# A change to a kernel

A Trainium2 kernel in Tile. Each change is traced through the code before it is run; then its result is given, and at the end why.

## The inputs

From the reference program:

~~~python
D_MODEL = 1024
BATCH = 1
SEQ = 2048
DEPTH = 1
GRID_W = 64
CTX_LEN = 256
HEAD_DIM = 64
ATTN_WIDTH = D_MODEL // 2
N_Q_HEADS = ATTN_WIDTH // HEAD_DIM
N_KV_HEADS = N_Q_HEADS // 4
Q_PER_KV = N_Q_HEADS // N_KV_HEADS
KV_WIDTH = N_KV_HEADS * HEAD_DIM
WINDOW = 128
BLOCK = 128
ROPE_BASE = 10000.0
RWKV_WIDTH = D_MODEL // 2
RWKV_HEAD_DIM = 64
RWKV_HEADS = RWKV_WIDTH // RWKV_HEAD_DIM
DECAY_LORA = 32
ICLR_LORA = 32
GATE_LORA = 96
RWKV_IN_WIDTH = 3 * RWKV_WIDTH + DECAY_LORA + ICLR_LORA + GATE_LORA
SHORT_CONV = 3
N_BRANCHES = 2
IN_WIDTH = ATTN_WIDTH + 2 * KV_WIDTH + RWKV_IN_WIDTH + N_BRANCHES * D_MODEL
D_FF = 4 * D_MODEL
N_MOD = 6
NORM_EPS = 1e-6
LNX_EPS = 1e-5 * RWKV_HEAD_DIM
IN_SPLITS = [ATTN_WIDTH, ATTN_WIDTH + KV_WIDTH, ATTN_WIDTH + 2 * KV_WIDTH,
             ATTN_WIDTH + 2 * KV_WIDTH + RWKV_IN_WIDTH]
kernel_name = "hybrid_gqa_rwkv7_dit_block"
_drawn_inputs = setup_inputs
def setup_inputs(seed: int = 0) -> dict:
    key = jax.random.key(seed)
    ks = iter(jax.random.split(key, 32))
    def nrm(shape, s):
        return jax.random.normal(next(ks), shape, jnp.float32) * s
    D = D_MODEL
    L = DEPTH
    conv_base = jnp.asarray([0.25, 1.0, 0.25], jnp.float32)[None, :, None]
    return {
        "x": nrm((BATCH, SEQ, D), 1.0),
        "c": nrm((BATCH, D), 1.0),
        "ctx": nrm((BATCH, CTX_LEN, D), 1.0),
        "c_ctx": nrm((D,), 1.0),
        "w_ada": nrm((L, D, N_MOD * D), 0.5 * D ** -0.5),
        "b_ada": nrm((L, N_MOD * D), 0.02),
        "norm1_g": 1.0 + nrm((L, D), 0.05),
        "w_in": nrm((L, D, IN_WIDTH), D ** -0.5),
        "sink": nrm((L, N_Q_HEADS), 0.5),
        "conv_w": conv_base + nrm((L, SHORT_CONV, RWKV_IN_WIDTH), 0.05),
        "decay_w0": nrm((L, 2, RWKV_WIDTH), 0.5),
        "decay_w2": nrm((L, 2, DECAY_LORA, RWKV_WIDTH), DECAY_LORA ** -0.5),
        "iclr_a0": nrm((L, 2, RWKV_WIDTH), 0.5),
        "iclr_a2": nrm((L, 2, ICLR_LORA, RWKV_WIDTH), ICLR_LORA ** -0.5),
        "gate_g2": nrm((L, GATE_LORA, RWKV_WIDTH), GATE_LORA ** -0.5),
        "k_k": 1.0 + nrm((L, RWKV_WIDTH), 0.1),
        "k_a": 1.0 + nrm((L, RWKV_WIDTH), 0.1),
        "r_k": nrm((L, RWKV_HEADS, RWKV_HEAD_DIM), 0.1),
        "lnx_w": 1.0 + nrm((L, RWKV_WIDTH), 0.05),
        "lnx_b": nrm((L, RWKV_WIDTH), 0.02),
        "w_branch_attn": nrm((L, ATTN_WIDTH, D), ATTN_WIDTH ** -0.5),
        "w_branch_rwkv": nrm((L, RWKV_WIDTH, D), RWKV_WIDTH ** -0.5),
        "w_out": nrm((L, D, D), D ** -0.5),
        "norm2_g": 1.0 + nrm((L, D), 0.05),
        "w_mlp_up": nrm((L, D, D_FF), D ** -0.5),
        "w_mlp_down": nrm((L, D_FF, D), D_FF ** -0.5),
        "norm_f_g": 1.0 + nrm((D,), 0.05),
    }
def setup_inputs(seed=0):
    import zlib
    import numpy as np
    out = dict(_drawn_inputs(seed))
    spreads = {}
    factors = {'ctx': 5.159,
     'norm1_g': 3.713,
     'sink': 8.0,
     'decay_w0': 3.491,
     'decay_w2': 3.727,
     'k_k': 200.0,
     'k_a': 3.036,
     'lnx_w': 64.0,
     'lnx_b': 200.0,
     'norm2_g': 8.0}
    for name, (base, spread) in spreads.items():
        noise = np.random.default_rng([zlib.crc32(name.encode()), seed]).standard_normal(out[name].shape)
        drawn = base * np.exp(spread * noise) if base else spread * noise
        out[name] = jnp.asarray(drawn.astype(out[name].dtype))
    for name, factor in factors.items():
        out[name] = (out[name] * factor).astype(out[name].dtype)
    return out
~~~

## The kernel

This version passes the check below. Parts that the changes do not touch are left out, as marked.

~~~python
from contextlib import ExitStack
import concourse.bass as bass
import concourse.tile as tile
from concourse import mybir
from concourse._compat import with_exitstack
F32 = mybir.dt.float32
F32R = mybir.dt.float32r
BF16 = mybir.dt.bfloat16
AF = mybir.ActivationFunctionType
ALU = mybir.AluOpType
AX = mybir.AxisListType
PSUM = bass.MemoryType.PSUM
DRAM = bass.MemoryType.DRAM
P = 128
D = 1024
KC = D // P
SEQ = 2048
CTX = 256
T = CTX + SEQ
H = 8
NP = 4
C = 64
NCH = T // C
W = 256
NW = T // W
CW = W // C
# ... lines 27 to 33 left out
GL8R, GBL = 1024, 256
THIRDS = (((0, 256), (256, 512)), ((1280, 384), (768, 512)), ((1664, 384), (2048, 256)))
@with_exitstack
def tile_hybrid_block(ctx: ExitStack, tc: tile.TileContext, io: dict, out: bass.AP, dbg=None, stop=99):
    nc = tc.nc
    act, dve, pool, pe, sp = nc.scalar, nc.vector, nc.gpsimd, nc.tensor, nc.sync
    dram = ctx.enter_context(tc.tile_pool(name="dram", bufs=1, space=DRAM))
    u_d = dram.tile([14, P, T], F32, name="u_d")
    q_d = dram.tile([NP, P, SEQ], F32, name="q_d")
    k_d = dram.tile([P, T], F32, name="k_d")
    g_d = dram.tile([16, P, SEQ], F32, name="g_d")
    h_d = dram.tile([P, KC, GL8R], F32, name="h_d")
    ka_d = dram.tile([2, NCH, P, NP, C], F32, name="ka_d")
    rho_d = dram.tile([2, NCH, P, NP, C], F32, name="rho_d")
    v_d = dram.tile([2, T, 2, NP, C], F32, name="v_d")
# ... lines 49 to 54 stand in the diff
    pp = const.tile([P, N_PP], F32, name="pp")
    sp.dma_start(out=pp, in_=io["pp"])
    ident = const.tile([P, P], F32, name="ident")
    sp.dma_start(out=ident, in_=io["ident"])
    expo = const.tile([P, 16], F32, name="expo")
    pool.memset(expo, -0.5)
    p12 = ExitStack()
    keep = p12.enter_context(tc.tile_pool(name="keep", bufs=1))
    cc = keep.tile([P, N_CC], F32, name="cc")
    sp.dma_start(out=cc, in_=io["cc"])
# ... lines 65 to 79 left out
    dve.tensor_scalar(out=kaa, in0=col(O_KA, 4), scalar1=-0.5, scalar2=1.0, op0=ALU.mult, op1=ALU.add)
# ... lines 81 to 85 left out
    sp.dma_start(out=cin, in_=io["cT"])
    act.activation(sil, cin, AF.Tanh, scale=0.5)
    dve.scalar_tensor_tensor(out=sil, in0=sil, scalar=1.0, in1=cin, op0=ALU.add, op1=ALU.mult)
    dve.tensor_scalar(out=sil, in0=sil, scalar1=0.5, scalar2=None, op0=ALU.mult)
    w_ada = io["w_ada"].rearrange("(k p) n -> p k n", p=P)
    silr = keep.tile([P, KC, 16, 2], F32, name="silr")
    dve.tensor_copy(silr, sil.unsqueeze(2).broadcast_to([P, KC, 16, 2]))
    def ada_rows(ps, k, wt, n):
        for q in range(4):
            pe.matmul(ps[32 * q:32 * q + 32, :n], silr[:, k], wt[:, q * n:(q + 1) * n], start=True, stop=True,
# ... lines 96 to 102 stand in the diff
        xs = []
        for t in range(t0, t0 + n, P):
            x = xpool.tile([P, D], F32, name="x")
            sp.dma_start(out=x, in_=io["ctx"][t:t + P] if t < CTX else io["x"][t - CTX:t - CTX + P])
# ... lines 107 to 113 stand in the diff
            sp.dma_start(out=wt, in_=w_ada[:, k, 0:2 * D])
            ps = adaps.tile([P, 512], F32, name="mod_ps")
            ada_rows(ps, k, wt, 512)
            if k == 0:
                dve.tensor_copy(rows, ps)
            else:
                dve.tensor_tensor(out=rows, in0=ps, in1=rows, op=ALU.add)
        ps = adaps.tile([P, 4, P], F32, name="mod_ps")
        for j in range(4):
            pe.transpose(ps[:, j], rows[:, j * P:(j + 1) * P], ident)
        for q in range(4):
            dve.tensor_tensor(out=mod1[:, q // 2, q % 2 * 4:q % 2 * 4 + 4], in0=ps[:, :, 32 * q:32 * q + 2],
                              in1=col(O_B + 4 * q, 4).unsqueeze(2).broadcast_to([P, 4, 2]), op=ALU.add)
        dve.scalar_tensor_tensor(out=mod1[:, 1], in0=mod1[:, 1], scalar=1.0,
                                 in1=col(O_G1, KC).unsqueeze(2).broadcast_to([P, KC, 2]),
# ... lines 129 to 134 stand in the diff
    def rstd_of(pl, x, tag, ss=None, sqtag=None, sqbufs=1):
        sq = pl.tile([P, D], BF16, name=f"sq_{tag}", tag=sqtag or f"sq_{tag}", bufs=sqbufs)
        if ss is None:
            ss = pl.tile([P, 1], F32, name=f"ss_{tag}")
            act.activation(sq, x, AF.Square, accum_out=ss)
        pool.tensor_scalar(out=ss, in0=ss, scalar1=1.0 / D, scalar2=1e-6, op0=ALU.mult, op1=ALU.add)
        pool.tensor_tensor(out=ss, in0=ss, in1=expo[:, 0:1], op=ALU.pow)
        return ss
    def split_w(pl, src, n, tag, hb, lb):
        lo = pl.tile([P, n], F32R, name=f"lo_{tag}", bufs=lb)
        hi = pl.tile([P, n], F32R, name=f"hi_{tag}", bufs=hb)
        return hi, lo
    def norm_block(t0, n, tag):
        hi = hpool.tile([P, KC, n], F32R, name=f"hh_{t0}", tag=f"hh{tag}")
        lo = hpool.tile([P, KC, n], F32R, name=f"hl_{t0}", tag=f"hl{tag}")
# ... lines 150 to 157 left out
        for k in range(KC):
            ps = trp.tile([P, 512], F32, name="tr")
            for i, x in enumerate(xs):
                pe.transpose(ps[:, i * P:(i + 1) * P], x[:, k * P:(k + 1) * P], ident)
            hf = epool.tile([P, 512], F32, name="hf")
            dve.tensor_scalar(out=hf[:, :n], in0=ps[:, :n], scalar1=mod1[:, 1, k, s:s + 1],
                              scalar2=mod1[:, 0, k, s:s + 1], op0=ALU.mult, op1=ALU.add)
            if CTX <= t0 < CTX + GL8R:
                sp.dma_start(out=h_d[:, k, t0 - CTX:t0 - CTX + n], in_=hf[:, :n])
            act.activation(hi[:, k, :], hf[:, :n], AF.Copy)
            pool.tensor_tensor(out=lo[:, k, :], in0=hf[:, :n], in1=hi[:, k, :].bitcast(F32), op=ALU.subtract)
        return hi, lo
    w_in = io["w_in"].rearrange("(k p) n -> p k n", p=P)
    def load_w(kind, c0, m):
        lo = wpool.tile([P, KC, P], F32R, name="w_lo")
        hi = wpool.tile([P, KC, P], F32R, name="w_hi")
        raw = wpool.tile([P, KC, P], F32, name="w_raw", bufs=2)
# ... lines 175 to 189 left out
    def rope(ps, t0, n, dst):
        l0 = t0 - CTX
        cs = epool.tile([P, 2, 512], F32, name="cs", bufs=1)
        sp.dma_start(out=cs[:, :, :n], in_=io["rope"][:, :, l0:l0 + n])
# ... lines 194 to 203 left out
    def project(blocks, hs, gs):
        for kind, g, c0, m in gs:
            wh, wl = load_w(kind, c0, m)
# ... lines 207 to 240 left out
    def constants():
        c1 = prep.tile([P, N_C1], F32, name="c1")
        sp.dma_start(out=c1, in_=io["c1"])
        lora = []
        for nm in ("decay_w2", "iclr_a2"):
            wr = prep.tile([96, 2, 512], F32R, name=f"{nm}_r")
            raw = wpool.tile([P, KC, P], F32, name="lraw", tag="w_raw", bufs=2)
            raw = raw[:96].rearrange("p (d a) n -> p d (a n)", d=2)
# ... lines 249 to 254 left out
    def conv(dst, src, g, m, tmp_tag):
        o = O_CONV + 3 * g
        n = dst.shape[-1]
        act.activation(dst, src[:, 1:1 + n], AF.Copy, scale=pp[:m, o + 1:o + 2])
        dve.scalar_tensor_tensor(out=dst, in0=src[:, 0:n], scalar=pp[:m, o:o + 1], in1=dst, op0=ALU.mult, op1=ALU.add)
        dve.scalar_tensor_tensor(out=dst, in0=src[:, 2:2 + n], scalar=pp[:m, o + 2:o + 3], in1=dst,
                                 op0=ALU.mult, op1=ALU.add)
    def halo(t0):
        lo = t0 == 0 or t0 == CTX
        hi = t0 + W == CTX or t0 + W == T
        return lo, hi
    def span(dst, t0):
        zl, zr = halo(t0)
        a, b = (1 if zl else 0), (W + 1 if zr else W + 2)
        if zl:
            pool.memset(dst[:, :, 0:1], 0.0)
        if zr:
            pool.memset(dst[:, :, W + 1:W + 2], 0.0)
        return slice(a, b), slice(t0 - 1 + a, t0 - 1 + b)
# ... lines 274 to 277 left out
    def prepare(t0):
# ... lines 279 to 281 left out
        ul = prep.tile([96, 3, W + 2], F32, name="ul")
        nl = 2 if isc else 3
        to, fr = span(ul[:, :nl], t0)
        for j in range(3):
            sp.dma_start(out=ul[32 * j:32 * j + 32, :2, to], in_=u_d[12, 0:64, fr].rearrange("(j p) t -> p j t", j=2))
        if not isc:
            sp.dma_start(out=ul[:, 2, to], in_=u_d[13, 0:96, fr])
        xw = []
        lw = prep.tile([96, W], F32, name="lw")
        for j in range(2):
            conv(lw, ul[:, j], 12 + j, 96, "lw")
            if j == 0:
                act.activation(lw, lw, AF.Tanh)
            x = prep.tile([96, W], F32R, name=f"xlr{j}")
            act.activation(x, lw, AF.Copy)
            dve.tensor_tensor(out=x[32:64], in0=lw[32:64], in1=x[32:64].bitcast(F32), op=ALU.subtract)
            xw.append(x)
        if not isc:
            sg = prep.tile([96, W], F32, name="sg")
            conv(sg, ul[:, 2], 14, 96, "sg")
            act.activation(sg, sg, AF.Tanh, scale=0.5)
            dve.tensor_scalar(out=sg, in0=sg, scalar1=0.5, scalar2=0.5, op0=ALU.mult, op1=ALU.add)
            sp.dma_start(out=sg_d[:, l0:l0 + W], in_=sg)
# ... lines 305 to 322 stand in the diff
                pe.transpose(vp[:, p].rearrange("t h c -> t (h c)"), rkv[p][:, 2, i * P:(i + 1) * P], ident)
            vt = prep.tile([P, 2, NP, C], F32, name="vt", bufs=2)
            act.activation(vt.rearrange("t h a c -> t a h c"), vp, AF.Copy)
# ... lines 326 to 339 stand in the diff
            for p in (2 * cpl, 2 * cpl + 1):
                nb = prp.tile([P, W], F32, name="nb_ps", tag="prp")
                pe.matmul(nb, c1[:H, C_SEL + p * P:C_SEL + (p + 1) * P], snt, start=True, stop=True)
                kk = prep.tile([P, W], F32, name="kk", bufs=3)
                dve.scalar_tensor_tensor(out=kk, in0=rkv[p][:, 1], scalar=hkk[:, p:p + 1], in1=nb, op0=ALU.mult,
                                         op1=ALU.mult)
                nkk.append(kk)
                kss.append(prep.tile([P, W], F32, name="ks", bufs=3))
            for d in range(2):
                o = (lambda a: a) if d == 0 else rv
                ka = prep.tile([P, CW, 2, C], F32, name="ka", bufs=2)
                rho = prep.tile([P, CW, 2, C], F32, name="rho", bufs=2)
                bk = prep.tile([P, CW, 2, 2, C], F32, name="bk", bufs=2)
                for e in range(2):
                    p = 2 * cpl + e
                    i = d * NP + p
                    r, k, v = rkv[p][:, 0], rkv[p][:, 1], rkv[p][:, 2]
                    kk, ks = nkk[e], kss[e]
                    zz = prp.tile([P, 2, W], F32, name="zz_ps", tag="prp")
                    for j in range(2):
                        pe.matmul(zz[:, j], lora[j][:, d, p * P:(p + 1) * P], xw[j], start=True, stop=True)
                    lam = prep.tile([P, W], F32, name="lam", bufs=2)
                    act.activation(ch(lam), o(ch(zz[:, 0])), AF.Tanh, scale=0.5, bias=hw0[:, i:i + 1])
                    ta = prep.tile([P, W], F32, name="ta", bufs=2)
                    act.activation(ch(ta), o(ch(zz[:, 1])), AF.Tanh, scale=0.5, bias=ha0[:, i:i + 1])
                    pool.tensor_scalar(out=lam, in0=lam, scalar1=C1, scalar2=C1, op0=ALU.mult, op1=ALU.add)
                    cum = prep.tile([P, W], F32, name="cum", bufs=2)
                    dve.tensor_tensor_scan(out=cum, data0=c1[:, C_RST:C_RST + W], data1=lam, initial=0.0,
                                           op0=ALU.mult, op1=ALU.add)
                    ep = prep.tile([P, CW, C + 1], F32, name="ep", bufs=2)
# ... lines 370 to 390 left out
                sp.dma_start(out=bk_d[d, c0:c0 + CW, :, pr, :].rearrange("c p e t -> p c e t"),
                             in_=bk.rearrange("p c e a t -> p c e (a t)"))
            if not isc:
                for e in range(2):
                    p = 2 * cpl + e
                    ks = kss[e]
                    dve.scalar_tensor_tensor(out=ks, in0=rkv[p][:, 0], scalar=col(O_RK + p), in1=ks, op0=ALU.mult,
                                             op1=ALU.mult)
                    bp = prp.tile([P, W], F32, name="bon_ps", tag="prp")
                    pe.matmul(bp, c1[:, C_BLK:C_BLK + P], ks, start=True, stop=True)
                    dve.tensor_tensor(out=bon[:, p], in0=bp, in1=rkv[p][:, 2], op=ALU.mult)
        if not isc:
            sp.dma_start(out=bon_d[:, :, l0:l0 + W].rearrange("a p t -> p a t"), in_=bon)
    ready = ((0, 1), (2, 3, 4, 5), (8, 7, 6))
    def norms(blocks):
        return [norm_block(t0, n, "a" if i == 0 else "b") for i, (t0, n) in enumerate(blocks)]
    hs = norms(THIRDS[0])
    for i, wins in enumerate(ready):
        project(THIRDS[i], hs, groups[:20])
        late = [(b, h) for b, h in zip(THIRDS[i], hs) if b[0] >= CTX + GL8R]
        if i + 1 < len(THIRDS):
            project(*zip(*late), groups[20:]) if late else None
        if i + 1 < len(THIRDS):
            hs = norms(THIRDS[i + 1])
        if i == 0:
            c1, lora = constants()
        for w in wins:
            prepare(w * W)
    project(THIRDS[-1], hs, groups[20:])
    p1.close()
    dump("u", u_d[:12]); dump("q", q_d); dump("kT", k_d); dump("vtok", vtok)
    dump("kap", ka_d); dump("rho", rho_d); dump("vv", v_d); dump("bk", bk_d); dump("bon", bon_d)
    dump("pc", pc); dump("sg", sg_d)
    if stop <= 1:
        p12.close()
        return
# ... lines 427 to 433 stand in the diff
    gtp = p2.enter_context(tc.tile_pool(name="gtp", bufs=1, space=PSUM, reuse_waits="tile"))
    oup = p2.enter_context(tc.tile_pool(name="oup", bufs=1, space=PSUM, reuse_waits="tile"))
    atp = p2.enter_context(tc.tile_pool(name="atp", bufs=2, space=PSUM, reuse_waits="tile"))
    WS = 2
    NWIN = NCH // WS
    NU = 2 * WS * NP
    NCC = CTX // C
    order = [list(range(NCH)), list(range(NCC - 1, -1, -1)) + list(range(NCH - 1, NCC - 1, -1))]
    hh = (slice(0, C), slice(C, P))
# ... lines 443 to 446 left out
    def bank(pl, name, tag):
        return pl.tile([P, 512], F32, name=name, tag=tag)
    def gram(ga, step, d):
        c = order[d][step]
        u0 = place(step, d)
        ka = rp.tile([P, NP, C], F32, name="kg")
        sp.dma_start(out=ka, in_=ka_d[d, c])
        bk = rp.tile([P, NP, P], F32, name="bkg")
        sp.dma_start(out=bk, in_=bk_d[d, c])
        g = bank(grp, "g", "gr").rearrange("p (a b) -> p a b", b=C)
        for p in range(NP):
            for r in hh:
                pe.matmul(g[r, p], bk[r, p, 0:C], ka[r, p], start=True, stop=True)
        dve.tensor_tensor(out=ga[:, u0:u0 + NP], in0=g[:, 0:NP], in1=strict, op=ALU.mult)
    def inverse(gl):
        au = rp.tile([P, 32, 32], F32, name="au", bufs=1)
        for qd in range(4):
            r = slice(qd * 32, qd * 32 + 32)
# ... lines 465 to 469 left out
        sp.dma_start(out=tn, in_=io["eye"])
# ... lines 471 to 505 left out
        for h in range(2):
            r = slice(h * C, h * C + 32)
            act.activation(st[r, :, 32:64], zp[r], AF.Copy)
# ... lines 509 to 516 left out
    def before(s):
        d, c = s.d, s.c
        s.ka = rp.tile([P, 2, NP, C], F32, name="ka", bufs=3)
        s.rho = rp.tile([P, NP, C], F32, name="rho", bufs=3)
        bk = rp.tile([P, NP, 2, C], F32, name="bks")
        src = bk_d[d, c].rearrange("p a (b t) -> p a b t", b=2)
        vs = v_d[d, c * C:(c + 1) * C]
        for h, r in enumerate(hh):
            sp.dma_start(out=s.ka[r, h], in_=ka_d[d, c, r])
        sp.dma_start(out=s.rho, in_=rho_d[d, c])
        sp.dma_start(out=bk[0:C], in_=src[0:C])
        for a in range(2):
            sp.dma_start(out=bk[C:P, :, 1 - a], in_=src[C:P, :, a])
        for h in range(2):
            sp.dma_start(out=s.w[hh[1 - h], :, h].rearrange("t u a c -> t u (a c)"),
                         in_=vs[:, h].rearrange("t a c -> t (a c)").unsqueeze(1).broadcast_to([C, 2, NP * C]))
        bh = rp.tile([P, NP, P], F32, name="bh", bufs=1)
        pool.tensor_tensor(out=bh, in0=bk.rearrange("p a b t -> p a (b t)"),
                           in1=pc[:, d, :, c:c + 1].broadcast_to([P, NP, P]), op=ALU.mult)
        tb = bank(auxp, "tb", "aux").rearrange("p (a b) -> p a b", a=NP)
        for p in range(NP):
            pe.transpose(tb[:, p], bh[:, p], ident)
        s.bt = rp.tile([P, NP, P], F32, name="bt", bufs=3)
        act.activation(s.bt, tb, AF.Copy)
        s.bm = rp.tile([P, 2, NP, C], F32, name="bm", bufs=3)
# ... lines 542 to 550 stand in the diff
        d, c, w = s.d, s.c, s.w
        xp = rp.tile([P, NP, C], F32, name="xp")
        for h, r in enumerate(hh):
            pool.tensor_tensor(out=xp[r], in0=w[r, 1, h], in1=pc[r, d, :, c:c + 1].broadcast_to([C, NP, C]), op=ALU.mult)
        cp = chp.tile([P, 2, NP, C], F32, name=f"ch{d}")
        for p in range(NP):
            for h, r in enumerate(hh):
                pe.matmul(cp[r, 0, p], s.ka[:, h, p], w[:, 1, h, p], start=True, stop=True)
        g = rp.tile([P, NP, C], F32, name="g")
        dve.tensor_copy(g, cp[:, 0])
        for p in range(NP):
            for r in hh:
                pe.matmul(cp[r, 0, p], st[r, s.u + p], g[r, p], start=True, stop=True)
        act.activation(w[0:C, 0, 0], cp[0:C, 0], AF.Copy)
        dve.tensor_copy(w[C:P, 0, 1], cp[C:P, 0])
        if nxt is not None:
            for p in range(NP):
                for h, r in enumerate(hh):
                    pe.matmul(cp[r, 0, p], s.bt[:, p, r], w[:, 0, h, p], start=True, stop=True)
            for h, r in enumerate(hh):
                dve.tensor_tensor(out=nxt.w[r, 1, h], in0=xp[r], in1=cp[r, 0], op=ALU.add)
# ... lines 572 to 574 left out
        for p in range(NP):
            for h, r in enumerate(hh):
                pe.matmul(yp[r, p], w[:, 0, h, p], s.bm[:, h, p], start=(p == 0), stop=False, skip_group_check=True)
        for p in range(NP):
            for h, r in enumerate(hh):
                pe.matmul(yp[r, p], w[r, 1, h, p], s.rho[r, p], start=False, stop=True, skip_group_check=True)
# ... lines 581 to 590 left out
        sp.dma_start(out=y_d[lc], in_=ysb)
# ... lines 592 to 597 left out
    NB = SEQ // P
    nsink = ap_.tile([P, H], F32, name="nsink")
    sinkb = ap_.tile([P, H], F32, name="sinkb")
    sp.dma_start(out=sinkb, in_=io["sink"].partition_broadcast(P))
# ... lines 602 to 607 left out
    sp.dma_start(out=am, in_=io["amask"])
# ... lines 609 to 613 left out
    HB = NB // 4
# ... lines 615 to 619 left out
    def key_span(n):
        q = n // HB * HB
        return max(q - 1, 0), min(q + HB + 1, NB)
    def load_k(at, t0, n):
        for g in range(2):
            for o in range(0, n, 512):
                m = min(512, n - o)
                raw = ap_.tile([P, 512], F32, name="kraw", tag="pT", bufs=3)
# ... lines 628 to 640 left out
    def attention(n):
# ... lines 642 to 651 left out
        lo = max(n - 1, 0)
        hi = min(n + 2, NB)
# ... lines 654 to 691 left out
        ts = ap_.tile([P, 2, NP, P], F32, name="ts", bufs=1)
# ... lines 693 to 719 left out
        sp.dma_start(out=ya_d[:, :, n * P:(n + 1) * P].rearrange("a p t -> p a t"), in_=ob)
    def ada2(m):
        rows = ap_.tile([P, 256], F32, name="ada_rows")
        for k in range(KC):
# ... lines 724 to 729 left out
            else:
                dve.tensor_tensor(out=rows, in0=ps[:, :256], in1=rows, op=ALU.add)
            yield
        ps = bank(atp, "adt", "at")
        for j in range(2):
            pe.transpose(ps[:, j * P:(j + 1) * P], rows[:, j * P:(j + 1) * P], ident)
        for j in range(2):
            dve.tensor_tensor(out=mod2[:, m, j:KC:2], in0=ps[:, j * P:(j + 1) * P:32],
                              in1=pp[:, O_B + 16 + m * KC + j:O_B + 16 + (m + 1) * KC:2], op=ALU.add)
        yield
    def load_gw(c0):
        lo = gap.tile([P, KC, P], F32R, name="gw_lo", bufs=2)
        hi = gap.tile([P, KC, P], F32R, name="gw_hi", bufs=2)
        raw = gap.tile([P, KC, P], F32, name="gw_raw", bufs=2)
        sp.dma_start(out=raw, in_=w_in[:, :, c0:c0 + P])
        act.activation(hi, raw, AF.Copy)
        pool.tensor_tensor(out=lo, in0=raw, in1=hi.bitcast(F32), op=ALU.subtract)
        return hi, lo
    def load_h(t0):
        hi = gap.tile([P, KC, GBL], F32R, name="gh")
        lo = gap.tile([P, KC, GBL], F32R, name="gl")
        for k in range(0, KC, 2):
            raw = gap.tile([P, 2, GBL], F32, name="graw", bufs=2)
            sp.dma_start(out=raw, in_=h_d[:, k:k + 2, t0:t0 + GBL])
            act.activation(hi[:, k:k + 2], raw, AF.Copy)
            pool.tensor_tensor(out=lo[:, k:k + 2], in0=raw, in1=hi[:, k:k + 2].bitcast(F32), op=ALU.subtract)
        return hi, lo
    def gate(t0, g, hi, lo):
        wh, wl = load_gw(groups[20 + g][2])
        ps = bank(gtp, "gt", "gt")
        gemm(ps, wh, wl, hi, lo, P, GBL)
# ... lines 761 to 766 stand in the diff
    cur = [open_step(0, d) for d in range(2)]
    for d in range(2):
        for h, r in enumerate(hh):
            pool.memset(cur[d].w[r, 1, h], 0.0)
        before(cur[d])
# ... lines 772 to 777 stand in the diff
                nxt = open_step(step + 1, d) if step + 1 < NCH else None
                chain(sts[w], cur[d], nxt)
                cur[d] = nxt
                if nxt is not None:
# ... lines 782 to 798 stand in the diff
    if stop <= 2:
        return
    x1_d = dram.tile([SEQ, D], F32, name="x1_d")
    h2_d = dram.tile([SEQ // P, P, KC, P], F32, name="h2_d")
    TB = 512
    dve.scalar_tensor_tensor(out=mod2[:, 2], in0=mod2[:, 2], scalar=1.0, in1=col(O_G2, KC), op0=ALU.add, op1=ALU.mult)
    late = ctx.enter_context(tc.tile_pool(name="late", bufs=1, reuse_waits="tile"))
    gate2 = late.tile([P, D], F32, name="gate2")
    p3 = ExitStack()
    mo = p3.enter_context(tc.tile_pool(name="mo", bufs=1, reuse_waits="tile"))
    mw = p3.enter_context(tc.tile_pool(name="mw", bufs=1, reuse_waits="tile"))
    mb = p3.enter_context(tc.tile_pool(name="mb", bufs=2, reuse_waits="tile"))
    mp = p3.enter_context(tc.tile_pool(name="mp", bufs=2, reuse_waits="tile"))
    mpb = p3.enter_context(tc.tile_pool(name="mpb", bufs=3, space=PSUM, reuse_waits="tile"))
    mtr = p3.enter_context(tc.tile_pool(name="mtr", bufs=2, space=PSUM, reuse_waits="tile"))
    mps = p3.enter_context(tc.tile_pool(name="mps", bufs=2, space=PSUM, reuse_waits="tile"))
    mt2 = p3.enter_context(tc.tile_pool(name="mt2", bufs=1, space=PSUM, reuse_waits="tile"))
    g2 = mb.tile([96, 512], F32, name="g2", bufs=1)
    sp.dma_start(out=g2, in_=io["gate_g2"])
# ... lines 818 to 837 stand in the diff
        yT = mp.tile([P, NP, TB], F32, name="yT", bufs=1)
        for i in range(TB // C):
            sp.dma_start(out=yT[:, :, i * C:(i + 1) * C], in_=y_d[t0 // C + i])
        yn = []
        for i in range(TB // P):
            ps = mtr.tile([P, 512], F32, name="mt")
            for p in range(NP):
                pe.transpose(ps[:, p * P:(p + 1) * P], yT[:, p, i * P:(i + 1) * P], ident)
            y3 = ps.rearrange("p (h c) -> p h c", c=C)
            s1 = mp.tile([P, 2, H], F32, name="s1")
            dve.tensor_reduce(out=s1[:, 0], in_=y3, axis=AX.X, op=ALU.add)
            dve.tensor_scalar(out=s1[:, 0], in0=s1[:, 0], scalar1=-1.0 / C, scalar2=None, op0=ALU.mult)
            yc = mp.tile([P, H, C], F32, name="yc", bufs=4)
            dve.tensor_tensor(out=yc, in0=y3, in1=s1[:, 0].unsqueeze(2).broadcast_to([P, H, C]), op=ALU.add)
            sq = mp.tile([P, H, C], F32, name="ysq", bufs=1)
            act.activation(sq, yc, AF.Square)
            dve.tensor_reduce(out=s1[:, 1], in_=sq, axis=AX.X, op=ALU.add)
            pool.tensor_scalar(out=s1[:, 1], in0=s1[:, 1], scalar1=1.0 / C, scalar2=1e-5 * C, op0=ALU.mult, op1=ALU.add)
            pool.tensor_tensor(out=s1[:, 1], in0=s1[:, 1], in1=expo[:, :H], op=ALU.pow)
            pool.tensor_tensor(out=yc, in0=yc, in1=s1[:, 1].unsqueeze(2).broadcast_to([P, H, C]), op=ALU.mult)
            yn.append(yc.rearrange("p h c -> p (h c)"))
        sgt = mp.tile([96, TB], F32, name="sgt", bufs=1)
        sp.dma_start(out=sgt, in_=sg_d[:, t0:t0 + TB])
        yh = mp.tile([P, NP, TB], F32R, name="yr_h", bufs=1)
        yl = mp.tile([P, NP, TB], F32R, name="yr_l", bufs=1)
        for p in range(NP):
            ps = mtr.tile([P, 512], F32, name="mt")
            for i in range(TB // P):
                pe.transpose(ps[:, i * P:(i + 1) * P], yn[i][:, p * P:(p + 1) * P], ident)
            yw = mp.tile([P, TB], F32, name="yw")
            act.activation(yw, ps, AF.Identity, scale=col(O_LW + p), bias=col(O_LB + p))
            bt = mp.tile([P, TB], F32, name="btile")
            sp.dma_start(out=bt, in_=bon_d[p, :, t0:t0 + TB])
            pool.tensor_tensor(out=yw, in0=yw, in1=bt, op=ALU.add)
            gp = mtr.tile([P, 512], F32, name="mt")
            pe.matmul(gp, g2[:, p * P:(p + 1) * P], sgt, start=True, stop=True)
# ... lines 874 to 886 stand in the diff
        for kh in range(2):
            ps = mt2.tile([P, 4, P], F32, name="mt2")
            hf = mw.tile([P, 4, P], F32, name="h2f", tag="wt", bufs=2)
            for k in range(4):
                pe.transpose(ps[:, k], x[:, (kh * 4 + k) * P:(kh * 4 + k + 1) * P], ident)
            for k in range(4):
                sc, bi = mod2[:, 2, kh * 4 + k:kh * 4 + k + 1], mod2[:, 1, kh * 4 + k:kh * 4 + k + 1]
                if k % 2:
                    act.activation(hf[:, k], ps[:, k], AF.Identity, scale=sc, bias=bi)
                else:
                    dve.tensor_scalar(out=hf[:, k], in0=ps[:, k], scalar1=sc, scalar2=bi, op0=ALU.mult, op1=ALU.add)
            sp.dma_start(out=h2_d[i, :, kh * 4:kh * 4 + 4], in_=hf)
    wo_h = mo.tile([P, KC, D], F32R, name="wo_h")
    wo_l = mo.tile([P, KC, D], F32R, name="wo_l")
    def merge_weights():
# ... lines 902 to 904 left out
        for m, half, dst in ((0, 0.5, gate1), (3, 1.0, (gate2[:, 0:512], gate2[:, 512:D]))):
            for hf in range(2):
                ps = mtr.tile([P, 512], F32, name="mt")
                for k in range(4):
                    dg = mw.tile([P, P], F32, name="dg", tag="x1t", bufs=2)
                    dve.tensor_scalar(out=dg, in0=ident, scalar1=mod2[:, m, hf * 4 + k:hf * 4 + k + 1],
                                      scalar2=half, op0=ALU.mult, op1=ALU.mult)
                    pe.matmul(ps[:, k * P:(k + 1) * P], ones, dg, start=True, stop=True)
                dve.tensor_copy(dst[hf], ps)
        w_out = io["w_out"].rearrange("(k p) n -> p k n", p=P)
        for k in range(KC):
            raw = mw.tile([P, D], F32, name="x1t", bufs=2)
            sp.dma_start(out=raw, in_=w_out[:, k])
            for hf in range(2):
                cs = slice(hf * 512, (hf + 1) * 512)
                dve.tensor_tensor(out=raw[:, cs], in0=raw[:, cs], in1=gate1[hf], op=ALU.mult)
# ... lines 921 to 949 stand in the diff
            for hf in range(2):
                cs = slice(hf * 512, (hf + 1) * 512)
                ps = mps.tile([P, 512], F32, name="mm")
                for k in range(KC):
                    lh, ll = mh[:, k, i * P:(i + 1) * P], ml[:, k, i * P:(i + 1) * P]
                    pe.matmul(ps, lh, wo_h[:, k, cs], start=(k == 0), stop=False)
                    pe.matmul(ps, lh, wo_l[:, k, cs], start=False, stop=False)
                    pe.matmul(ps, ll, wo_h[:, k, cs], start=False, stop=(k == KC - 1))
                dve.tensor_tensor(out=x[:, cs], in0=ps, in1=x[:, cs], op=ALU.add)
            sp.dma_start(out=x1_d[t0 + i * P:t0 + (i + 1) * P], in_=x)
            second_norm(x, tb * (TB // P) + i)
    p3.close()
# ... lines 962 to 964 left out
    p4 = ExitStack()
    hp = p4.enter_context(tc.tile_pool(name="h2", bufs=1, reuse_waits="tile"))
    fd = p4.enter_context(tc.tile_pool(name="fd", bufs=4, reuse_waits="tile"))
    fx = p4.enter_context(tc.tile_pool(name="fx", bufs=1, reuse_waits="tile"))
    fp = p4.enter_context(tc.tile_pool(name="fp", bufs=2, reuse_waits="tile"))
    fw = p4.enter_context(tc.tile_pool(name="fw", bufs=2, reuse_waits="tile"))
    fps = p4.enter_context(tc.tile_pool(name="fps", bufs=3, space=PSUM, reuse_waits="tile"))
    fds = p4.enter_context(tc.tile_pool(name="fds", bufs=5, space=PSUM, reuse_waits="tile"))
    w_up = io["w_mlp_up"].rearrange("(k p) n -> p k n", p=P)
    w_dn = io["w_mlp_down"].rearrange("(k p) n -> p k n", p=P)
# ... lines 975 to 977 left out
    def split_raw(hi, lo, src, gate=None, eng=pool):
        raw = fw.tile(list(hi.shape), F32, name="raw", bufs=2)
        sp.dma_start(out=raw, in_=src)
        if gate is not None:
            dve.tensor_tensor(out=raw, in0=raw, in1=gate, op=ALU.mult)
        act.activation(hi, raw, AF.Copy)
        eng.tensor_tensor(out=lo, in0=raw, in1=hi.bitcast(F32), op=ALU.subtract)
    def up_weights(fg):
        ws = []
        for j in range(fg * FG, (fg + 1) * FG):
            pl = fx if j % 4 == 3 else fw
            hi, lo = [pl.tile([P, KC, P], F32R, name=f"up_{a}{j % 4}", bufs=1) for a in "hl"]
# ... lines 990 to 992 left out
    def down_weights(fg):
        ws = []
        for j in range(fg * FG, (fg + 1) * FG):
            hi, lo = [fd.tile([P, D], F32R, name=f"dn_{a}") for a in "hl"]
# ... lines 997 to 999 left out
    def begin(hf):
# ... lines 1001 to 1003 left out
        for b, (hh, hl) in enumerate(h2):
            if b:
                up.append(up_weights(1))
            for i in range(TB // P):
                ts = slice(i * P, (i + 1) * P)
# ... lines 1009 to 1023 left out
    def down_tile(first, dn, g, i, acc):
        gh, glo = g
        for nf in range(2):
            cs = slice(nf * 512, (nf + 1) * 512)
# ... lines 1028 to 1040 left out
        sp.dma_start(out=out[0, t0:t0 + P], in_=x)
# ... lines 1042 to 1045 left out
    sp.dma_start(out=gfb, in_=io["gf"].partition_broadcast(P))
# ... lines 1047 to 1082 left out
def layout(inputs):
# ... lines 1084 to 1088 left out
    io = {}
# ... lines 1090 to 1094 left out
        io[n] = I[n][0]
# ... lines 1096 to 1099 left out
    conv = []
# ... lines 1101 to 1152 left out
def kernel(**inputs):
# ... lines 1154 to 1158 left out
    io = {k[3:]: nc.dram_tensor(k, v.shape, mybir.dt.from_np(v.dtype), kind="ExternalInput").ap()
# ... lines 1160 to 1165 left out
~~~

## The check

Each version is built for the chip and then run in the instruction-level simulator with its race detector on. The run must end, and the outputs must be finite and agree with the reference within bounds. A version can fail by a data race, a semaphore race, a deadlock, NaN or inf, wrong values, a read of memory that it has not written, or a refusal by the build. The simulator fills memory that was never written with NaN and refuses most reads of bytes that still belong to an earlier tile. Tile gives a tile its slot at its first write; tiles of one tag take their slots in the order in which the code first writes them, while other ready work may be reordered; a deadlock over slots is found when the kernel is built. The race detector takes semaphore waits and drains, with what follows from them, as order. Queue order serves between TensorE's matmuls and transposes, except in the row-tile case below; on another engine it does not order a compute instruction's write after an earlier compute instruction's read, whatever the distance. It also counts as data races, when nothing orders them, two engines on one PSUM bank and 32-partition quadrant, reads included; two matmuls from different row tiles of one tiling mode into one bank and quadrant; and two Pool instructions in which different Q7 cores both read or both write the same 16 partitions, the cores being counted from each operand's start partition. A wait on an engine's compute instruction covers its earlier compute instructions. Most reads of SBUF or PSUM bytes last written under another tensor's name are refused, padding included.

## Change 1, to the kernel above

~~~diff
--- before.py
+++ after.py
@@ -49,6 +49,7 @@
     bk_d = dram.tile([2, NCH, P, NP, 2 * C], F32, name="bk_d")
     y_d = dram.tile([SEQ // C, P, NP, C], F32, name="y_d")
     ya_d = dram.tile([NP, P, SEQ], F32, name="ya_d")
+    ma_d = dram.tile([KC, P, SEQ], F32, name="ma_d")
     bon_d = dram.tile([NP, P, SEQ], F32, name="bon_d")
     sg_d = dram.tile([96, SEQ], F32, name="sg_d")
     const = ctx.enter_context(tc.tile_pool(name="const", bufs=1))
@@ -96,7 +97,6 @@
                       tile_position=(0, 32 * q))
     p1 = ExitStack()
     prep = p1.enter_context(tc.tile_pool(name="prep", bufs=1, side="right"))
-    epool = p1.enter_context(tc.tile_pool(name="ev", bufs=2, side="right"))
     wpool = p1.enter_context(tc.tile_pool(name="w1", bufs=2, side="right"))
     xpool = p1.enter_context(tc.tile_pool(name="xin", bufs=4, side="right"))
     def load_x(t0, n):
@@ -107,7 +107,7 @@
             xs.append(x)
         return xs
     ahead = load_x(0, 512)
-    with tc.tile_pool(name="ada", bufs=6) as adap, tc.tile_pool(name="adaps", bufs=2, space=PSUM) as adaps:
+    with tc.tile_pool(name="ada", bufs=8) as adap, tc.tile_pool(name="adaps", bufs=2, space=PSUM) as adaps:
         rows = adap.tile([P, 512], F32, name="ada_rows", bufs=1)
         for k in range(KC):
             wt = adap.tile([P, 2 * D], F32, name="ada_w")
@@ -129,6 +129,7 @@
                                  op0=ALU.add, op1=ALU.mult)
     dump("mod1", mod1)
     hpool = p1.enter_context(tc.tile_pool(name="hT", bufs=1))
+    epool = p1.enter_context(tc.tile_pool(name="ev", bufs=2))
     acc = p1.enter_context(tc.tile_pool(name="acc", bufs=3, space=PSUM))
     trp = p1.enter_context(tc.tile_pool(name="trp", bufs=2, space=PSUM))
     prp = p1.enter_context(tc.tile_pool(name="prp", bufs=3, space=PSUM))
@@ -305,18 +306,31 @@
         rkv = []
         ssp = prp.tile([P, W // P, H], F32, name="ss_ps", tag="prp")
         for p in range(NP):
-            u3 = prep.tile([P, 3, W + 2], F32, name="u3", bufs=2)
-            to, fr = span(u3, t0)
-            sp.dma_start(out=u3[:, :, to], in_=u_d[p:12:NP, :, fr].rearrange("j p t -> p j t"))
+            u1 = prep.tile([P, 1, W + 2], F32, name="u1", bufs=2)
+            to, fr = span(u1, t0)
+            sp.dma_start(out=u1[:, 0, to], in_=u_d[NP + p, :, fr])
             x3 = prep.tile([P, 3, W], F32, name="x3", bufs=4)
-            for j in range(3):
-                conv(x3[:, j], u3[:, j], 4 * j + p, P, "x3")
+            conv(x3[:, 1], u1[:, 0], NP + p, P, "x3")
             sq = prep.tile([P, W], F32, name="ksq", bufs=1)
             act.activation(sq, x3[:, 1], AF.Square, scale=col(O_KK + p))
             for i in range(W // P):
                 pe.matmul(ssp[:, i, 2 * p:2 * p + 2], sq[:, i * P:(i + 1) * P], c1[:, C_HS:C_HS + 2],
                           start=True, stop=True)
             rkv.append(x3)
+        sn = prep.tile([P, W // P, H], F32, name="sn")
+        dve.tensor_scalar(out=sn, in0=ssp, scalar1=1e-24, scalar2=None, op0=ALU.max)
+        pool.tensor_tensor(out=sn, in0=sn, in1=expo.rearrange("p (a b) -> p a b", b=H), op=ALU.pow)
+        snp = prp.tile([H, W], F32, name="snt_ps", tag="prp")
+        for i in range(W // P):
+            pe.transpose(snp[:, i * P:(i + 1) * P], sn[:, i, :], ident)
+        snt = prep.tile([H, W], F32, name="snt")
+        act.activation(snt, snp, AF.Copy)
+        for p, x3 in enumerate(rkv):
+            u2 = prep.tile([P, 2, W + 2], F32, name="u2", bufs=2)
+            to, fr = span(u2, t0)
+            sp.dma_start(out=u2[:, :, to], in_=u_d[p:12:2 * NP, :, fr].rearrange("j p t -> p j t"))
+            for j in range(2):
+                conv(x3[:, 2 * j], u2[:, j], 2 * NP * j + p, P, "x3")
         for i in range(W // P):
             vp = prp.tile([P, NP, 2, C], F32, name="vt_ps", tag="prp")
             for p in range(NP):
@@ -326,14 +340,6 @@
             sp.dma_start(out=v_d[0, t0 + i * P:t0 + (i + 1) * P], in_=vt)
             back = v_d[1, t0 + i * P:t0 + (i + 1) * P].rearrange("(b t) h a c -> b t h a c", b=2)
             sp.dma_start(out=back[:, ::-1], in_=vt)
-        sn = prep.tile([P, W // P, H], F32, name="sn")
-        dve.tensor_scalar(out=sn, in0=ssp, scalar1=1e-24, scalar2=None, op0=ALU.max)
-        pool.tensor_tensor(out=sn, in0=sn, in1=expo.rearrange("p (a b) -> p a b", b=H), op=ALU.pow)
-        snp = prp.tile([H, W], F32, name="snt_ps", tag="prp")
-        for i in range(W // P):
-            pe.transpose(snp[:, i * P:(i + 1) * P], sn[:, i, :], ident)
-        snt = prep.tile([H, W], F32, name="snt")
-        act.activation(snt, snp, AF.Copy)
         bon = None if isc else prep.tile([P, NP, W], F32, name="bon")
         for cpl in range(NP // 2):
             nkk, kss = [], []
@@ -427,7 +433,6 @@
     p2 = ExitStack()
     rp = p2.enter_context(tc.tile_pool(name="rp", bufs=2, reuse_waits="tile"))
     ap_ = p2.enter_context(tc.tile_pool(name="attn", bufs=1, reuse_waits="tile"))
-    gap = p2.enter_context(tc.tile_pool(name="gates", bufs=1, reuse_waits="tile"))
     chp = p2.enter_context(tc.tile_pool(name="chp", bufs=1, space=PSUM, reuse_waits="tile"))
     auxp = p2.enter_context(tc.tile_pool(name="auxp", bufs=1, space=PSUM, reuse_waits="tile"))
     grp = p2.enter_context(tc.tile_pool(name="grp", bufs=1, space=PSUM, reuse_waits="tile"))
@@ -542,9 +547,13 @@
         for h, r in enumerate(hh):
             g = bank(auxp, "gb", "aux").rearrange("p (b a t) -> p b a t", b=2, a=NP)
             q = hh[1 - h]
-            for p in range(NP):
-                pe.matmul(g[:, 0, p], bk[r, p].rearrange("p b t -> p (b t)"), s.rho[r, p], start=True, stop=True)
-                pe.matmul(g[q, 1, p], bk[r, p, 1 - h], s.ka[r, h, p], start=True, stop=True)
+            for p, o in [(0, h), (0, 1 - h), (1, h), (0, 2), (2, h), (1, 1 - h), (3, h), (1, 2), (2, 1 - h), (2, 2), (3, 1 - h), (3, 2)]:
+                if o == 3:
+                    pe.matmul(g[:, 0, p], bk[r, p].rearrange("p b t -> p (b t)"), s.rho[r, p], start=True, stop=True)
+                elif o < 2:
+                    pe.matmul(g[hh[o], 0, p], bk[r, p, o], s.rho[r, p], start=True, stop=True)
+                else:
+                    pe.matmul(g[q, 1, p], bk[r, p, 1 - h], s.ka[r, h, p], start=True, stop=True)
             dve.tensor_tensor(out=s.bm[:, h], in0=g[:, 0], in1=incl, op=ALU.mult)
             dve.tensor_tensor(out=s.ka[q, h], in0=g[q, 1], in1=strict[q], op=ALU.mult)
     def chain(st, s, nxt):
@@ -761,6 +770,38 @@
         ob = gap.tile([P, GBL], F32, name="gob", bufs=2)
         act.activation(ob, ps[:, :GBL], AF.Tanh, scale=0.5)
         sp.dma_start(out=g_d[g, :, t0:t0 + GBL], in_=ob)
+    def branch_weights(brp, raw_of):
+        hi = brp.tile([P, NP, D], F32R, name="wa_h")
+        lo = brp.tile([P, NP, D], F32R, name="wa_l")
+        w = io["w_branch_attn"].rearrange("(h a c) n -> h c a n", h=2, a=NP)
+        for j in range(KC):
+            cs = slice(j * P, (j + 1) * P)
+            raw = raw_of([P, NP, P])
+            for h, r in enumerate(hh):
+                sp.dma_start(out=raw[r], in_=w[h, :, :, cs])
+            act.activation(hi[:, :, cs], raw, AF.Copy)
+            pool.tensor_tensor(out=lo[:, :, cs], in0=raw, in1=hi[:, :, cs].bitcast(F32), op=ALU.subtract)
+        return hi, lo
+    def branch(brp, raw_of, wa, t):
+        ts = slice(t * GBL, (t + 1) * GBL)
+        hi = brp.tile([P, NP, GBL], F32R, name="ya_h")
+        lo = brp.tile([P, NP, GBL], F32R, name="ya_l")
+        for a in range(0, NP, 2):
+            raw = raw_of([P, 2, GBL])
+            sp.dma_start(out=raw, in_=ya_d[a:a + 2, :, ts].rearrange("a p t -> p a t"))
+            act.activation(hi[:, a:a + 2], raw, AF.Copy)
+            pool.tensor_tensor(out=lo[:, a:a + 2], in0=raw, in1=hi[:, a:a + 2].bitcast(F32), op=ALU.subtract)
+        for j in range(KC):
+            cs = slice(j * P, (j + 1) * P)
+            gt = brp.tile([P, GBL], F32, name="gt", bufs=2)
+            sp.dma_start(out=gt, in_=g_d[j, :, ts])
+            ps = bank(gtp, "gt", "gt")
+            for k in range(NP):
+                pe.matmul(ps[:, :GBL], wa[0][:, k, cs], hi[:, k], start=(k == 0), stop=False)
+                pe.matmul(ps[:, :GBL], wa[0][:, k, cs], lo[:, k], start=False, stop=False)
+                pe.matmul(ps[:, :GBL], wa[1][:, k, cs], hi[:, k], start=False, stop=(k == NP - 1))
+            dve.scalar_tensor_tensor(out=gt, in0=gt, scalar=1.0, in1=ps[:, :GBL], op0=ALU.add, op1=ALU.mult)
+            sp.dma_start(out=ma_d[j, :, ts], in_=gt)
     gate_work = [(t0, g) for t0 in range(0, GL8R, GBL) for g in range(16)]
     AHEAD = 3
     sts = [window(w) for w in range(AHEAD)]
@@ -772,6 +813,9 @@
     load_k(0, 0, CTX)
     hs = None
     mods = (x for m in range(4) for x in ada2(m))
+    pg = ExitStack()
+    gap = pg.enter_context(tc.tile_pool(name="gates", bufs=1, reuse_waits="tile"))
+    seen = held = done = 0
     for w in range(NWIN):
         for step in range(w * WS, w * WS + WS):
             for d in range(2):
@@ -782,17 +826,27 @@
                     before(nxt)
         if w + AHEAD < NWIN:
             sts.append(window(w + AHEAD))
-        if w < NB:
-            if w % HB == 0:
-                b0, b1 = key_span(w)
+        while seen < min(NB, (w + 1) * NB // 15):
+            if seen % HB == 0:
+                b0, b1 = key_span(seen)
                 load_k(CTX, CTX + b0 * P, (b1 - b0) * P)
-            attention(w)
-            for _ in range(3):
-                next(mods, None)
-            for t0, g in gate_work[4 * w:4 * w + 4]:
-                if g == 0:
-                    hs = load_h(t0)
-                gate(t0, g, *hs)
+            attention(seen)
+            seen += 1
+        for _ in range(3):
+            next(mods, None)
+        for t0, g in gate_work[6 * w:6 * w + 6]:
+            if g == 0:
+                hs = load_h(t0)
+            gate(t0, g, *hs)
+        if w == 11:
+            pg.close()
+            brp = p2.enter_context(tc.tile_pool(name="branch", bufs=1, reuse_waits="tile"))
+            def raw_of(shape):
+                return brp.tile(shape, F32, name="raw", tag="raw", bufs=2)
+            wa = branch_weights(brp, raw_of)
+        while w >= 11 and done < min(1 * (w - 11 + 1), seen // 2 if w < NWIN - 1 else SEQ // GBL):
+            branch(brp, raw_of, wa, done)
+            done += 1
     p2.close()
     p12.close()
     dump("y", y_d); dump("ya", ya_d)
@@ -818,20 +872,12 @@
     def split(dh, dl, src):
         act.activation(dh, src, AF.Copy)
         pool.tensor_tensor(out=dl, in0=src, in1=dh.bitcast(F32), op=ALU.subtract)
-    w_br = [io["w_branch_attn"], io["w_branch_rwkv"]]
-    def load_branch(b, j):
-        lo = mb.tile([P, NP, P], F32R, name=f"br_lo{b}", bufs=2)
-        hi = mb.tile([P, NP, P], F32R, name=f"br_hi{b}", bufs=2)
-        raw = mb.tile([P, NP, P], F32, name="br_raw", bufs=2)
-        w = w_br[b][:, j * P:(j + 1) * P]
-        if b == 0:
-            w = w.rearrange("(h a c) n -> h c a n", h=2, a=NP)
-            for h in range(2):
-                sp.dma_start(out=raw[h * C:h * C + C], in_=w[h])
-        else:
-            sp.dma_start(out=raw, in_=w.rearrange("(a p) n -> p a n", p=P))
-        act.activation(hi, raw, AF.Copy)
-        pool.tensor_tensor(out=lo, in0=raw, in1=hi.bitcast(F32), op=ALU.subtract)
+    def load_branch(j):
+        lo = mb.tile([P, NP, P], F32R, name="br_lo")
+        hi = mb.tile([P, NP, P], F32R, name="br_hi")
+        raw = mb.tile([P, NP, P], F32, name="br_raw")
+        sp.dma_start(out=raw, in_=io["w_branch_rwkv"][:, j * P:(j + 1) * P].rearrange("(a p) n -> p a n", p=P))
+        split(hi, lo, raw)
         return hi, lo
     def rwkv_out(tb):
         t0 = tb * TB
@@ -874,13 +920,6 @@
             dve.tensor_tensor(out=yw, in0=gp, in1=yw, op=ALU.mult)
             split(yh[:, p], yl[:, p], yw)
         return yh, yl
-    def attn_out(tb):
-        yah = mb.tile([P, NP, TB], F32R, name="ya_h", bufs=1)
-        yal = mb.tile([P, NP, TB], F32R, name="ya_l", bufs=1)
-        yar = mp.tile([P, NP, TB], F32, name="yT", bufs=1)
-        sp.dma_start(out=yar, in_=ya_d[:, :, tb * TB:(tb + 1) * TB].rearrange("a p t -> p a t"))
-        split(yah, yal, yar)
-        return yah, yal
     def second_norm(x, i):
         ss = rstd_of(mw, x, "n2")
         dve.tensor_scalar(out=x, in0=x, scalar1=ss, scalar2=None, op0=ALU.mult)
@@ -921,29 +960,28 @@
             act.activation(wo_h[:, k], raw, AF.Copy)
             (pool, dve)[k % 2].tensor_tensor(out=wo_l[:, k], in0=raw, in1=wo_h[:, k].bitcast(F32), op=ALU.subtract)
     blocks = (1, 0, 2, 3)
-    br = [rwkv_out(blocks[0]), attn_out(blocks[0])][::-1]
+    br = rwkv_out(blocks[0])
     for at, tb in enumerate(blocks):
         t0 = tb * TB
         mh = mo.tile([P, KC, TB], F32R, name="m_h", bufs=1)
         ml = mo.tile([P, KC, TB], F32R, name="m_l", bufs=1)
         for j in range(KC):
             gt = mb.tile([P, 2, TB], F32, name="gt")
-            for b in range(2):
-                sp.dma_start(out=gt[:, b], in_=g_d[b * KC + j, :, t0:t0 + TB])
-            for b, (sh, sl) in enumerate(br):
-                wh, wl = load_branch(b, j)
-                ps = mpb.tile([P, 512], F32, name="mb")
-                for k in range(NP):
-                    pe.matmul(ps, wh[:, k], sh[:, k], start=(k == 0), stop=False)
-                    pe.matmul(ps, wh[:, k], sl[:, k], start=False, stop=False)
-                    pe.matmul(ps, wl[:, k], sh[:, k], start=False, stop=(k == NP - 1))
-                dve.scalar_tensor_tensor(out=gt[:, b], in0=gt[:, b], scalar=1.0, in1=ps, op0=ALU.add, op1=ALU.mult)
+            sp.dma_start(out=gt[:, 0], in_=ma_d[j, :, t0:t0 + TB])
+            sp.dma_start(out=gt[:, 1], in_=g_d[KC + j, :, t0:t0 + TB])
+            wh, wl = load_branch(j)
+            ps = mpb.tile([P, 512], F32, name="mb")
+            for k in range(NP):
+                pe.matmul(ps, wh[:, k], br[0][:, k], start=(k == 0), stop=False)
+                pe.matmul(ps, wh[:, k], br[1][:, k], start=False, stop=False)
+                pe.matmul(ps, wl[:, k], br[0][:, k], start=False, stop=(k == NP - 1))
+            dve.scalar_tensor_tensor(out=gt[:, 1], in0=gt[:, 1], scalar=1.0, in1=ps, op0=ALU.add, op1=ALU.mult)
             dve.tensor_tensor(out=gt[:, 0], in0=gt[:, 0], in1=gt[:, 1], op=ALU.add)
             split(mh[:, j], ml[:, j], gt[:, 0])
         if at == 0:
             merge_weights()
         if at + 1 < len(blocks):
-            br = [rwkv_out(blocks[at + 1]), attn_out(blocks[at + 1])][::-1]
+            br = rwkv_out(blocks[at + 1])
         for i in range(TB // P):
             x = mw.tile([P, D], F32, name="x1t", bufs=2)
             sp.dma_start(out=x, in_=io["x"][t0 + i * P:t0 + (i + 1) * P])
~~~

### Trace

1. The diff by hunk.
 - `ma_d` is a new DRAM tile [8, 128, 2048].
 - `epool` leaves the right side and opens on the left after `hT`; `ada` goes from 6 to 8 buffers.
 - `prepare`: `u3` becomes `u1` (the k row) and `u2` (the r and v rows), and the `sn`/`snp`/`snt` block moves ahead of the v transposes (tag `prp`, 3 banks).
 - `gap` leaves `p2` for a later `pg` stack.
 - `before`: the two matmuls per `p` become three, in a listed order, in the `aux` bank.
 - `branch_weights` and `branch` are new (pool `branch`, bank `gt`, output `ma_d`).
 - The window loop has new counts: `seen`, `done`, six gates per window, and a pool swap at `w == 11`.
 - Phase 3 drops `attn_out` and reads `ma_d` into `gt[:, 0]`; `load_branch` handles only rwkv.

2. Does the `ada` growth fit? `ada` is 8 × 8192 + 2048 = 67584 bytes. Afterwards `hT` holds hi and lo at 384 and 512 columns, 2 × (12288 + 16384) = 57344, plus `ev`. The printed part of `ev` is `hf` 2 × 2048 and `cs` 4096, 8192 in all, with other tiles in left-out lines. The move of `ev` by itself leaves the total of `hT` + `ev` with the right side what it was. The ada phase loses `ev` and gains 16384. The full sum cannot be formed from the printed lines, and nothing printed points to an overflow.

3. Do `u1` and `u2` bring the right rows? The old row for index j was 4j + p. `u_d[NP + p]` is j = 1, with conv group `NP + p`. `u_d[p:12:2 * NP]` gives p and p + 8, with groups `2 * NP * j + p` = p and 8 + p, written to `x3[:, 0]` and `x3[:, 2]`. For p = 3 the rows are 7, then 3 and 11. `span` zeroes the halo columns of each new tile when a sequence edge is met, and the DMA fills the remaining columns. Every byte that conv reads has a writer.

4. Can the moved `sn` block jam `prp`? First writes are now `ssp`, `snp`, `vp`, `vp`. The second `vp` takes the bank of `ssp`, whose only reader is the `dve.tensor_scalar` writing `sn`, already issued. `rkv` holds four `x3` tiles with `bufs=4`, and in the code their part 1 comes before parts 0 and 2. No cycle. `snt` is still written before the `nb` matmuls that read it.

5. Does the `before` list cover every product? For each p from 0 to 3 the entries are h, 1 - h and 2, twelve in all; `o == 3` never occurs. For h = 0, o = 0 writes `g[0:64, 0, p]` from `bk[r, p, 0]` and o = 1 writes `g[64:128, 0, p]` from `bk[r, p, 1]`: the two halves of the old 128-column product. For h = 1 the same mapping holds, including the swapped blocks in `bk[C:P]`. Entry 2 is the old `g[q, 1, p]` matmul.

6. Does the split disturb PSUM? All groups are start and stop in one matmul, and none accumulates later. The Trainium skill's page "PSUM — Partial Sum Buffer" says `first_mm` clears bits, not data, over the bank and quadrants written, so finished products survive. Within one h every matmul uses the one row tile r, so no row tiles mix. The next h takes the same `aux` slot only after both DVE reads of `g`. That place is sound.

7. Is `gap` bound before use and finished before its close? `gate`, `load_h` and `load_gw` run only inside the window loop, after the pool opens. Gate work is 4 × 16 = 64 items at six per window: w = 0 takes 0 to 5, w = 10 takes 60 to 63, w = 11 none. `mods` has 4 × 9 = 36 steps at three per window, ending at w = 11 before `pg.close()`.

8. Does the replacement pool fit? `gates` holds 24576 for weights, 16384 for `gh` and `gl`, 4096 for `graw`, 2048 for `gob`: 47104. `branch` holds 32768 for `wa_h` and `wa_l`, 8192 for `ya_h` and `ya_l`, 2048 for `gt`, 4096 for `raw`: 47104. Equal, unless left-out lines put more in `gates`, which would only help.

9. Is attention ahead of `branch`? `min(NB, (w + 1) * NB // 15)` gives 1 at w = 0, 8 at w = 7, 14 at w = 13, and 16 at w = 14. At w = 11, `seen` is 12 and `branch` t = 0 reads blocks 0 and 1. `load_k` fires at `seen` 0, 4, 8, 12. In `branch`, weights use the old head layout, K is 128, N is 256, the output lies in one bank, and only DVE reads it. Operands are legal, and `g_d[j, :, ts]` is complete by w = 10.

10. Does `branch` cover all of `ma_d`? It needs `SEQ // GBL` = 8 calls. `NCH` is 2304 / 64 = 36, `NWIN` is 18, so the last w is 17. The bound is `min(1 * (w - 11 + 1), seen // 2 if w < NWIN - 1 else SEQ // GBL)`. The conditional is only the second argument of `min`.
 - w = 11: min(1, 6) = 1, t = 0.
 - w = 14: min(4, 8) = 4, t = 3.
 - w = 16: min(6, 8) = 6, t = 5.
 - w = 17: min(7, 8) = 7, t = 6.
 The loop then ends with `done` = 7. No later printed line calls `branch`. Block t = 7, tokens 1792 to 2047, is never computed.

11. Who reads those bytes? Phase 3 walks `blocks = (1, 0, 2, 3)`. At tb = 3, t0 = 1536 and `sp.dma_start(out=gt[:, 0], in_=ma_d[j, :, t0:t0 + TB])` reads tokens 1536 to 2047. The upper 256 columns have no writer under `ma_d` or otherwise. The DMA for `gt[:, 0]` reads the NaN fill there.

12. Phase 3 otherwise: `gt[:, 1]` reads row KC + j, `br[0]` and `br[1]` are the hi and lo of `rwkv_out`, and the three products with `load_branch(j)` match the old b = 1 pass. The removed `attn_out` leaves no reader of its tiles.

13. Weighing. The missing eighth branch block is certain on every schedule, and no earlier fault was found. Its source is a read of unwritten DRAM. Since such memory is filled with NaN, the likely report is a non-finite value at that DMA or the add after it; a report as an unwritten read is the near alternative. The forecast is failure through NaN in tokens 1792 to 2047.

Verdict before the run: it produces NaN or inf (chance of passing: 3 in 100).

### Result

The version produced NaN or inf.

~~~text
NonfiniteError: ma_d_68 has 32768 nan elements, 50%
~~~

## Trying a fix

Step 10 found this: `done` ends at 7 of 8. Phase 3's `gt[:, 0]` load at tb = 3 reads 128 × 512 elements of `ma_d`; block t = 7, 128 × 256 = 32768 of them, is unwritten, the message's 50%. The last window's limit must not be capped by the outer `min`.

~~~diff
--- before.py
+++ after.py
@@ -845,5 +845,5 @@
                 return brp.tile(shape, F32, name="raw", tag="raw", bufs=2)
             wa = branch_weights(brp, raw_of)
-        while w >= 11 and done < min(1 * (w - 11 + 1), seen // 2 if w < NWIN - 1 else SEQ // GBL):
+        while w >= 11 and done < (min(w - 10, seen // 2) if w < NWIN - 1 else SEQ // GBL):
             branch(brp, raw_of, wa, done)
             done += 1
~~~

Windows 11 to 16 still run one block each, so `done` is 6 before w = 17, where the limit is now 8 and blocks 6 and 7 both run. `seen` is 16 by then, so their `ya_d` columns are written. The extra call reuses the slots and the `gt` bank as earlier calls do and adds no space. What remains is a race or value fault that the NaN stopped from being reported; none shows in the printed lines. Chance of passing: 91 in 100.

The patched version passed the check.

The pass confirms that all eight blocks of `ma_d` get written; the patched version was not run on a chip. The patch cures the fault: w = 17 runs blocks 6 and 7, and nothing of the change is undone. The pass tests the change's hunks only together.

## Why change 1 failed

Every block that a later phase reads must have been written before that phase reads it. The rule comes from the code: phase 3 reads all `SEQ` tokens of `ma_d`. Before the change `attn_out` ran once for each entry of `blocks`, so no count could fall short. A chip would be harmed too (not run): phase 3 would use whatever the DRAM held for the missing 256 tokens.

The trace in hindsight. The forecast of failure was right. Steps 10 and 11 decided it: block t = 7 is never computed, and phase 3 reads it.

Recounted: 64 gate items end at w = 10, 36 `mods` steps end at w = 11, both pools come to 47104 bytes in their printed tiles, and `seen` is 12 at w = 11 and 16 at w = 14.

The first result settles step 13's doubt between a NaN report and an unwritten-read report, and shows that the build found space, which step 2 could not total and step 8 left partly to left-out lines. It stopped at `ma_d`, the source of that DMA. The patched version passed, so no second fault was hidden behind the NaN in this check.

To carry over. When a change spreads block work over loop trips under a pacing bound, evaluate that bound at the last trip with its real operator grouping, and compare the final count with the number of blocks the later phase reads.
